# A change to a kernel

A Trainium2 kernel in raw Bass. Each change is traced through the code before it is run; then its result is given, and at the end why.

## The inputs

From the reference program:

~~~python
D_MODEL = 1024
BATCH = 1
SEQ = 256
DEPTH = 2
DEC_BATCH = 8
DEC_SEQ = 8
PAST_LEN = 2048
PAGE_SIZE = 128
D_MIX = D_MODEL
D_ATTN = D_MIX // 2
D_HG = D_MIX // 4
D_CONV = D_MIX - D_ATTN - D_HG
HEAD_DIM = 64
N_HEADS = D_ATTN // HEAD_DIM
N_KV_HEADS = 2
D_KV = N_KV_HEADS * HEAD_DIM
WINDOW = 128
ROPE_THETA = 10000.0
HG_DV = 64
HG_HEADS = D_HG // HG_DV
HG_DK = 64
D_FORGET = HG_HEADS * HG_DK
HG_CHUNK = 64
CONV_WIDTH = 3
D_IN = D_ATTN + 2 * D_KV + 2 * D_FORGET + 2 * D_HG + 3 * D_CONV
D_FF = 2816
FFN_RES_WEIGHT = 0.5
N_SUB = 3
RMS_EPS = 1e-6
NEG_BIG = -1e30
kernel_name = 'hymba_hgrn2_swa_conv_macaron_step'
F32 = jnp.float32
_drawn_inputs = setup_inputs
def setup_inputs(seed: int = 0) -> dict:
    key = jax.random.key(seed)
    ks = jax.random.split(key, 24)
    def nrm(k, shape, s):
        return jax.random.normal(k, shape, F32) * s
    win_buf = min(WINDOW, PAST_LEN)
    return {
        'x_prompt': nrm(ks[0], (BATCH, SEQ, D_MODEL), 1.0),
        'x_sample': nrm(ks[1], (DEC_BATCH, DEC_SEQ, D_MODEL), 1.0),
        'cache_k_win': nrm(ks[2], (DEPTH, DEC_BATCH, win_buf, N_KV_HEADS, HEAD_DIM), 1.0),
        'cache_v_win': nrm(ks[3], (DEPTH, DEC_BATCH, win_buf, N_KV_HEADS, HEAD_DIM), 1.0),
        'state_hgrn': nrm(ks[4], (DEPTH, DEC_BATCH, HG_HEADS, HG_DK, HG_DV), 0.5),
        'state_conv': nrm(ks[5], (DEPTH, DEC_BATCH, CONV_WIDTH - 1, D_CONV), 1.0),
        'c_prompt': nrm(ks[6], (BATCH, D_MODEL), 1.0),
        'c_sample': nrm(ks[7], (DEC_BATCH, D_MODEL), 1.0),
        'ada_w': nrm(ks[8], (DEPTH, D_MODEL, N_SUB * 3 * D_MODEL), 0.5 * D_MODEL ** -0.5),
        'ada_b': nrm(ks[9], (DEPTH, N_SUB * 3 * D_MODEL), 0.01),
        'norm_pre': 1.0 + nrm(ks[10], (DEPTH, N_SUB, D_MODEL), 0.05),
        'norm_post': 1.0 + nrm(ks[11], (DEPTH, N_SUB, D_MODEL), 0.05),
        'ffn_w_in': nrm(ks[12], (DEPTH, 2, D_MODEL, 2 * D_FF), D_MODEL ** -0.5),
        'ffn_w_out': nrm(ks[13], (DEPTH, 2, D_FF, D_MODEL), D_FF ** -0.5),
        'mix_w_in': nrm(ks[14], (DEPTH, D_MODEL, D_IN), D_MODEL ** -0.5),
        'mix_w_out': nrm(ks[15], (DEPTH, D_MIX, D_MODEL), D_MIX ** -0.5),
        'attn_sinks': nrm(ks[16], (DEPTH, N_HEADS), 0.5),
        'hgrn_lower_bounds': nrm(ks[17], (DEPTH, D_FORGET), 0.5),
        'hgrn_gnorm': 1.0 + nrm(ks[18], (DEPTH, HG_DV), 0.05),
        'conv_w': nrm(ks[19], (DEPTH, CONV_WIDTH, D_CONV), CONV_WIDTH ** -0.5),
    }
def setup_inputs(seed=0):
    import zlib
    import numpy as np
    out = dict(_drawn_inputs(seed))
    spreads = {}
    factors = {}
    for name, (base, spread) in spreads.items():
        noise = np.random.default_rng([zlib.crc32(name.encode()), seed]).standard_normal(out[name].shape)
        drawn = base * np.exp(spread * noise) if base else spread * noise
        out[name] = __import__('jax').numpy.asarray(drawn.astype(out[name].dtype))
    for name, factor in factors.items():
        out[name] = (out[name] * factor).astype(out[name].dtype)
    return out
~~~

## The kernel

This version passes the check below. Parts that the changes do not touch are left out, as marked.

~~~python
from contextlib import ExitStack
import numpy as np
import concourse.bass as bass
from concourse import mybir
F32 = mybir.dt.float32
F32R = mybir.dt.float32r
ACT = mybir.ActivationFunctionType
ALU = mybir.AluOpType
AX = mybir.AxisListType
P = 128
D = 1024
KT = D // P
# ... lines 13 to 26 left out
IT_IN, IT_OUT, IT_MI, IT_MO = 11, 4, 5, 2
W_IN, W_OUT = KT * 256, (FT // 2) * 256
OFF_F0I = 0
OFF_F0O = OFF_F0I + IT_IN
OFF_MI = OFF_F0O + IT_OUT
OFF_MO = OFF_MI + IT_MI
OFF_F1I = OFF_MO + IT_MO
OFF_F1O = OFF_F1I + IT_IN
# ... lines 35 to 40 stand in the diff
DIAG = -1
LEVELS = [0, 1, 2, DIAG, 3, 4, 5]
NL = len(LEVELS)
NLS = 4
CH = 64
# ... lines 46 to 52 left out
C_RS = C_SQ + NB
NC_ = C_RS + T
R_AB, R_PRE, R_POST, R_SINK, R_SINKS, R_GN, R_CW = 0, 72, 96, 120, 128, 130, 131
NR = 137
ACT_CHAIN = 7
# ... lines 58 to 64 stand in the diff
    i = np.arange(P)
    c[i, C_ID + i] = 1
    lo = i % HD < HD // 2
    c[(i + 32)[lo], C_ROT + i[lo]] = -1
    c[(i - 32)[~lo], C_ROT + i[~lo]] = 1
# ... lines 70 to 101 left out
def trunk(nc, A, O):
    ctx = ExitStack()
    with ctx:
# ... lines 105 to 186 left out
        s_first = [sem(f"s_first{i}") for i in range(START)]
# ... lines 188 to 260 left out
        def _(sp):
# ... lines 262 to 266 left out
            for u in range(START):
                if u == START - 1:
                    sp.wait_ge(s_part, 2)
                sp.dma_start(first[u], ADA[(DEPTH - 1) * UNITS + U_C + 4 + u]).then_inc(s_first[u], 16)
# ... lines 271 to 278 left out
            def unit(l, u):
                conditioning(START + l * UNITS + u, ADA[l * UNITS + u])
            def ffn_in(l, f, off, uoff):
                def both(it):
                    for slot in (0, 1):
                        weights(l * ITS + off + it, slot, WIN_[(l * 2 + f) * 2 * IT_IN + it * 2 + slot], W_IN)
                both(0)
# ... lines 286 to 291 stand in the diff
                        unit(l, uoff + 1 + it)
            def ffn_out(l, f, off, uoff):
                with sp.Fori(0, IT_OUT) as it:
                    for slot in (0, 1):
                        weights(l * ITS + off + it, slot, WOUT[(l * 2 + f) * 2 * IT_OUT + it * 2 + slot], W_OUT)
                    if uoff is not None:
                        unit(l, uoff + it)
            with sp.Fori(0, DEPTH) as l:
                ffn_in(l, 0, OFF_F0I, U_A)
                ffn_out(l, 0, OFF_F0O, U_B)
# ... lines 302 to 308 stand in the diff
                        sp.dma_start(vc[:], A["v"][l]).then_inc(s_cache, 16)
                        sp.dma_start(s0[:], A["s"][l]).then_inc(s_cache, 16)
# ... lines 311 to 319 stand in the diff
            for k in range(0, KT, 2):
                sp.wait_ge(s_x, KT * 3 * DEPTH + k + 2)
                sp.dma_start(O["x"][:, k:k + 2, :], x[:, k:k + 2, :]).then_inc(s_out, 16)
            sp.wait_ge(s_out, 16 * (KT // 2 + 7 * DEPTH))
            sp.wait_ge(s_st, 32 * DEPTH)
        @block.tensor
        def _(pe):
# ... lines 327 to 332 left out
            def partial(u, src=None):
                if src is None:
                    pe.wait_ge(s_ada[0], 16 * (u - START + 1))
                    pe.wait_ge(s_ada[1], 16 * (u - START + 1))
                    src = first[6]
                else:
                    pe.wait_ge(s_first[u], 16)
                pe.wait_ge(s_adp, u + 1)
                for i in (0, 1):
                    for j in range(4):
                        k = 2 * j + i
                        last = mm(PS[32 * j:32 * j + 32, 6, 0:256], cT[:, k, :], src[:, k * 256:(k + 1) * 256],
                                  start=(i == 0), stop=(i == 1))
                last.then_inc(s_part, 1)
            def summed(u):
                pe.wait_ge(s_adp, u + 2)
                pe.wait_ge(s_mod, u + 1)
                for i in (0, 1):
                    last = mm(PS[:, 7, 16 * i:16 * i + NS], adp[:, i * P:(i + 1) * P], sel, start=True, stop=True)
                last.then_inc(s_adt, 1)
# ... lines 353 to 355 left out
            def pair(slot, bank, norm=None, hook=None):
                if norm is not None:
                    pe.wait_ge(s_hls, norm + 1)
                for t in (0, 1):
                    for k in range(KT):
                        if norm is not None and t == 0:
# ... lines 362 to 376 left out
            def ffn_in(l, f, off, uoff):
                if uoff is not None:
                    u0 = START + l * UNITS + uoff
                    partial(u0)
                def body(it, n=None):
                    g = l * ITS + off + it
# ... lines 383 to 394 stand in the diff
                    body(it)
                if uoff is not None:
                    summed(u0 + IT_IN)
            def ffn_out(l, f, off, uoff):
                pe.wait_ge(s_hl, (2 * l + f) * IT_IN + (FT // 2 + 1) // 2 + 1)
                hold(pe)
                with pe.Fori(0, IT_OUT) as it:
                    g = l * ITS + off + it
                    if uoff is not None:
                        partial(START + l * UNITS + uoff + it)
# ... lines 405 to 415 left out
                    if uoff is not None:
                        summed(START + l * UNITS + uoff + it)
            def turn(src, bank, done):
                for t in range(3):
                    for a in (0, 1):
                        w = P if t < 2 else NB * TS
                        out = PS[0:w, bank + t // 2, (t % 2) * 256 + a * P:(t % 2) * 256 + (a + 1) * P]
# ... lines 423 to 429 stand in the diff
                    partial(u)
            def rotated(tiles):
                for n, t in enumerate(tiles):
                    last = mm(PS[:, 4 + n, 0:T], rotm, z[:, t, :], start=True, stop=True)
# ... lines 434 to 437 left out
                    last = nc.tensor.transpose(PS[0:w, 5, t * P:(t + 1) * P], z[:, Z_V, t * P:t * P + w], ident)
                last.then_inc(ev["vtp"], 1)
            def mixer(l):
                pe.wait_ge(ev["kh"], l + 1)
# ... lines 442 to 448 stand in the diff
                n = 0
                for a in (0, 1):
                    for cp in range(3):
                        bank = 2 - 2 * (n % 2)
# ... lines 453 to 469 left out
                        if n == 2:
                            pe.wait_ge(ev["kt"], l + 1)
                            hold(pe)
                            for c2 in (0, 1):
                                for b in (0, 1):
                                    for c in (0, 1):
                                        rows = slice(64 * c, 64 * c + 64)
                                        last = mm(PS[:, 4 + c, c2 * 256 + b * P:c2 * 256 + (b + 1) * P],
# ... lines 478 to 485 stand in the diff
                for t in range(NG):
                    for n in (0, 1):
                        rows = slice(64 * n, 64 * n + 64)
# ... lines 489 to 495 stand in the diff
                hold(pe)
                for c in range(5):
                    rows = slice(64 * (c % 2), 64 * (c % 2) + 64)
                    for a in (0, 1):
# ... lines 500 to 503 left out
                            mm(PS[:, 4 + c % 2, col:col + CH], DS[:, d // 2, d % 2, a, :],
                               eb[:, a * T + c * CH:a * T + (c + 1) * CH], start=True, stop=False)
                        for e in (0, 1):
                            last = mm(PS[64 * e:64 * e + 64, 4 + c % 2, col:col + CH],
# ... lines 508 to 514 stand in the diff
                for a in (0, 1):
                    for b in range(NB):
                        for e in (0, 1):
                            rows = slice(64 * e, 64 * e + 64)
# ... lines 519 to 534 left out
                hold(pe)
                for a in (0, 1):
                    for e in (0, 1):
                        h = 2 * a + e
# ... lines 539 to 545 stand in the diff
                for b in range(NB):
                    for n in (0, 1):
                        rows = slice(64 * n, 64 * n + 64)
                        q = qs[rows, b, :]
# ... lines 550 to 553 left out
                last.then_inc(ev["ss"], 1)
                pe.wait_ge(ev["exn"], l + 1)
                pe.wait_ge(ev["orr"], l + 1)
                for n in (0, 1):
# ... lines 558 to 564 stand in the diff
                for n in (0, 1):
                    last = mm(PS[64 * n:64 * n + 64, 0, :], va[:, 0, 64 * n:64 * n + 64], PT[:, n, :],
                              start=True, stop=True)
                last.then_inc(ev["pv"], 1)
                pe.wait_ge(ev["ssd"], l + 1)
                pe.wait_ge(ev["ssd2"], l + 1)
                for s in range(4):
                    kb, n = s // 2, s % 2
                    for t in range(NG):
# ... lines 574 to 580 stand in the diff
                    for kb in (0, 1):
                        last = mm(PS[64 * n:64 * n + 64, 1, :], va[:, kb, 64 * n:64 * n + 64], PT[:, 2 * kb + n, :],
                                  start=(kb == 0), stop=(kb == 1))
                last.then_inc(ev["pv"], 1)
                pe.wait_ge(ev["sexn"], l + 1)
                for n in (0, 1):
                    for g in (0, 1):
                        c0 = (2 * n + g) * P
# ... lines 589 to 595 stand in the diff
                    rows = slice(64 * n, 64 * n + 64)
                    mm(PS[rows, 2, 0:256], va[0:64, 2, rows], PN[:, 256 * n:256 * (n + 1)], start=True, stop=True)
                    for b in range(NB):
                        c0 = (b // 4) * P + 32 * (b % 4)
# ... lines 600 to 607 stand in the diff
            for u in range(START):
                partial(u, first[u])
                if u:
                    summed(u - 1)
            summed(START - 1)
            with pe.Fori(0, DEPTH) as l:
# ... lines 614 to 620 stand in the diff
                    pe.wait_ge(s_za, 5 * l + it + 1)
                    pair(0, 0, 3 * l + 1 if it == 0 else None)
                    if it == 2:
                        pe.wait_ge(s_za, 5 * l + 3)
# ... lines 625 to 628 left out
                        pe.wait_ge(s_zd, 5 * l + 4)
                        pe.wait_ge(ev["it"], l + 1)
                        rotated((Z_K, Z_A))
                    if it == 4:
# ... lines 633 to 646 stand in the diff
                    if it == 0:
                        pe.wait_ge(ev["mixl"], 3 * (l + 1))
                    else:
# ... lines 650 to 664 stand in the diff
                x_stats(3 * l + 3)
        @block.scalar
        def _(act):
            a_ = nc.scalar.activation
# ... lines 669 to 673 left out
            def ada_copy(u):
                act.wait_ge(s_part, u + 2)
                act.wait_ge(s_adt, u + 1)
                a_(adp[:], PS[:, 6, 0:256], ACT.Copy).then_inc(s_adp, 1)
# ... lines 678 to 693 left out
            def x_norm(n, m):
                for k in range(KT):
                    act.wait_ge(s_mt, KT * n + k + 1)
                    a_(hmh[:, k, 0:TP], sq[:, k, 0:TP], ACT.Identity, bias=mod[m][:, 8 + k, 0:1]).then_inc(s_hmh, 1)
                    if k == 0:
                        act.wait_ge(s_ms, n + 1)
                        a_(seq(hmh[:]), pre[:], ACT.Copy).then_inc(s_hms, 1)
            def y_norm(n, bank):
                rms(bank, rst2[:], s_pr, 1.0 / D, s_pst, n + 1)
            def squares(out_tiles, bank, pair_):
                act.wait_ge(s_acc, pair_ + 1)
                a_(sq[:, 0:2, :], PS[:, bank:bank + 2, 0:T], ACT.Square).then_inc(s_sqd, 1)
# ... lines 706 to 712 stand in the diff
                    i = (2 * l + f) * IT_IN + it
                    act.wait_ge(s_used[0], g + 2)
                    act.wait_ge(s_uread, i + 1)
                    a_(sg, PS[:, 0:2, 0:T], ACT.Silu).then_inc(s_gread, 1)
                    hi_split(0, g + 1, width)
                    if uoff is not None:
                        ada_copy(u0 + 1 + it)
                    hi_split(1, g + 1, width)
                    act.wait_ge(s_uread, i + 2)
                    a_(hh[:, bass.ds(it * 2, 2), :], hf, ACT.Copy).then_inc(s_hh, 1)
                with act.Fori(0, IT_IN - 1) as it:
                    body(it, W_IN)
                body(IT_IN - 1, W_OUT)
            def ffn_out(l, f, off, uoff, n):
                exp_set()
                def body(it, width, end=False):
# ... lines 729 to 731 left out
                    if uoff is not None:
                        ada_copy(START + l * UNITS + uoff + it)
                    act.wait_ge(s_used[1], g + 2)
                    squares(bass.ds(it * 2, 2), 4, 4 * n + it).then_inc(s_sqp, 1)
                    if not end:
                        hi_split(1, g + 1, width)
                with act.Fori(0, IT_OUT - 1) as it:
# ... lines 739 to 745 stand in the diff
                    act.wait_ge(ev["f"], l + 1)
                    a_(zf, zf, ACT.Ln).then_inc(ev["g"], 1)
                if it == 2:
                    act.wait_ge(ev["itp"], l + 1)
# ... lines 750 to 760 left out
                    act.wait_ge(ev["vtp"], l + 1)
                    a_(va[:, 0:2, :], PS[:, 5, 0:256], ACT.Copy)
                    a_(va[0:64, 2, :], PS[0:64, 5, 256:384], ACT.Copy).then_inc(ev["vt"], 1)
            def mixer(l):
# ... lines 765 to 771 stand in the diff
                act.wait_ge(ev["ob"], l + 1)
                o4 = z[:, Z_Q:Z_Q + 2, :].rearrange("p a (c t) -> p a c t", t=CH)
                a_(o4[:, :, 0:5:2, :], PS[:, 4, 0:6 * CH].rearrange("p (a c t) -> p a c t", a=2, c=3), ACT.Copy)
                a_(o4[:, :, 1:4:2, :], PS[:, 5, 0:4 * CH].rearrange("p (a c t) -> p a c t", a=2, c=2),
                   ACT.Copy).then_inc(ev["oev"], 1)
# ... lines 777 to 783 stand in the diff
                for h in range(NH):
                    last = a_(SC0[:, h, :], SC0[:, h, :], ACT.Exp, bias=mx[:, h:h + 1], accum_out=den[:, h:h + 1])
                last.then_inc(ev["exd"], 1)
# ... lines 787 to 793 stand in the diff
                for n in (0, 1):
                    for g in (0, 1):
                        i = 16 + 2 * n + g
# ... lines 797 to 823 stand in the diff
            a_(cT[:, :, 0:NS], cT[:, :, 0:NS], ACT.Silu).then_inc(s_c, 1)
            act.wait_ge(ev["lbd"], 1)
            exp_set()
            a_(lbt[:, 0:DEPTH, :], lbt[:, 0:DEPTH, :], ACT.Exp).then_inc(ev["lbe"], 1)
# ... lines 828 to 830 left out
            for u in range(START):
                ada_copy(u)
# ... lines 833 to 839 left out
            with act.Fori(0, DEPTH) as l:
                ch.base, ch.n = l * ACT_CHAIN, 0
                hi_split(0, l * ITS, W_IN)
                ada_copy(START + l * UNITS + U_A)
                x_norm(3 * l, 2)
                hi_split(1, l * ITS, W_IN)
# ... lines 846 to 854 stand in the diff
                        silu_set()
                    act.wait_ge(s_used[0], g + 2)
                    a_(z[:, 4 * it:4 * it + 2, :], PS[:, 0:2, 0:T],
# ... lines 858 to 864 stand in the diff
                mixer(l)
                act.wait_ge(ev["dss"], l + 1)
                for e in (0, 1):
                    act.dma_start(O["sp"][l, e],
# ... lines 869 to 877 left out
                act.dma_start(O["conv"][l], cso[:]).then_inc(s_out, 16)
                for it in range(IT_MO):
                    g = l * ITS + OFF_MO + it
                    n = 12 * l + 4 + 2 * it
# ... lines 882 to 898 stand in the diff
                ffn_out(l, 1, OFF_F1O, None, 3 * l + 2)
                y_norm(3 * l + 2, 0)
                x_rms(3 * l + 3)
                assert ch.n == ACT_CHAIN, ch.n
        @block.vector
        def _(dve):
# ... lines 905 to 911 left out
            def mod_out(u, m, j, bias):
                dve.wait_ge(s_adt, u + 2)
                src = PS[:, 7, 0:32].rearrange("p (i s) -> p i s", i=2)[:, :, 0:NS]
                tt(mod[m][:, bass.ds(j, 2), :], src, bias.unsqueeze(2).to_broadcast([P, 2, NS]), ALU.add)\
                    .then_inc(s_mod, 1)
            def ready(u):
                dve.wait_ge(s_mod, u + 2)
            def group_bias(m, j):
                return par[:, bass.ds(R_AB + 24 * m + j, 2)]
# ... lines 921 to 928 left out
            def x_norm(n, m):
                dve.wait_ge(s_r, n + 1)
                def scaled(k):
                    stt(sq[:, k, 0:TP], x[:, k, 0:TP], mod[m][:, 16 + k, 0:1], rst[:, 0:TP],
                        ALU.mult, ALU.mult).then_inc(s_mt, 1)
                def low(k):
                    dve.wait_ge(s_hmh, KT * n + k + 1)
                    dve.wait_ge(s_mt, KT * n + k + 1)
                    stt(hml[:, k, 0:TP], sq[:, k, 0:TP], mod[m][:, 8 + k, 0:1], hmh[:, k, 0:TP].bitcast(F32),
                        ALU.add, ALU.subtract).then_inc(s_hml, 1)
                scaled(0)
                dve.wait_ge(s_pre, 2 * n + 1)
                done = ch.mark(tt(pre[:], pre[:], rst[:, TP:T].rearrange("p (b t) -> p b t", t=TS).unsqueeze(1)
                                  .to_broadcast([P, KT, NB, TS]), ALU.mult))
                scaled(1)
                ch.wait(done)
                tt(pre[:], pre[:], by_seq(mod[m], 8), ALU.add).then_inc(s_ms, 1)
                low(0)
                scaled(2)
                dve.wait_ge(s_hms, n + 1)
                dve.wait_ge(s_ms, n + 1)
                tt(seq(hml[:]), pre[:], seq(hmh[:].bitcast(F32)), ALU.subtract).then_inc(s_hls, 1)
                for k in range(1, KT):
                    if k + 2 < KT:
                        scaled(k + 2)
                    low(k)
# ... lines 955 to 979 left out
            def ffn_in(l, f, off, uoff, m):
                if uoff is not None:
                    u0 = START + l * UNITS + uoff
                def body(it, width):
                    g = l * ITS + off + it
                    i = (2 * l + f) * IT_IN + it
                    lo_split(0, g + 1, width)
                    dve.wait_ge(s_used[1], g + 2)
                    dve.wait_ge(s_gread, i + 2)
                    dve.wait_ge(s_hl, i + 1)
                    tt(hf, sg, PS[:, 2:4, 0:T], ALU.mult).then_inc(s_uread, 1)
                    if uoff is not None:
                        mod_out(u0 + it, m, 2 * it, group_bias(m, 2 * it))
                    lo_split(1, g + 1, width)
                    dve.wait_ge(s_hh, i + 1)
                    dve.wait_ge(s_uread, i + 2)
                    tt(hl[:, bass.ds(it * 2, 2), :], hf, hh[:, bass.ds(it * 2, 2), :].bitcast(F32),
                       ALU.subtract).then_inc(s_hl, 1)
                with dve.Fori(0, IT_IN - 1) as it:
                    body(it, W_IN)
                body(IT_IN - 1, W_OUT)
                if uoff is not None:
                    mod_out(u0 + IT_IN, m, 2 * IT_IN, group_bias(m, 2 * IT_IN))
            def ffn_out(l, f, off, uoff, m, sub, n):
                ready(START + l * UNITS + (U_A if f == 0 else U_C) + 11)
# ... lines 1005 to 1009 left out
                def body(it, width, end=False):
# ... lines 1011 to 1013 left out
                    if uoff is not None and not end:
                        mod_out(START + l * UNITS + uoff + it, 1, 2 * it, group_bias(1, 2 * it))
# ... lines 1016 to 1019 left out
                    body(it, W_OUT)
                body(IT_OUT - 1, W_IN if uoff is not None else 0, True)
                if uoff is not None:
                    it = IT_OUT - 1
# ... lines 1024 to 1031 stand in the diff
                if it == 0:
                    dve.wait_ge(s_za, 5 * l + 2)
                    ch.link(ts(zf, zf, 1.0, None, ALU.add))
                    ch.link(v.reciprocal(zf, zf))
                    for a in (0, 1):
# ... lines 1037 to 1081 left out
            def mixer(l):
                dve.wait_ge(ev["rp"], 3 * l + 3)
                n = 0
                for a in (0, 1):
                    for cp in range(3):
# ... lines 1087 to 1091 left out
                            tt(am[rows, e, 0:w * CH], PS[rows, 2 - 2 * (n % 2) + e, 0:w * CH], gram[rows, 0:w * CH],
                               ALU.mult).then_inc(ev["am"], 1)
                        for e in (0, 1):
                            dve.wait_ge(ev["am"], 12 * l + 2 * n + e + 1)
                            v.tensor_reduce(AT[rows, 2 * a + e, cp, :],
# ... lines 1097 to 1104 stand in the diff
                    last = tt(DS[:, :, c], PS[:, 4 + c, :].rearrange("p (c a v) -> p c a v", c=2, a=2),
                              bd.unsqueeze(1).unsqueeze(1).to_broadcast([P, 2, 2, P]), ALU.mult)
                ch.link(last)
                for c in range(1, 4):
                    d, b = DS[:, c // 2, c % 2], DS[:, (c - 1) // 2, (c - 1) % 2]
# ... lines 1110 to 1118 left out
                              par[:, R_SINKS:R_SINKS + 2].unsqueeze(2).unsqueeze(3).to_broadcast([P, 2, 2, 1]))
                dve.wait_ge(ev["sc"], l + 1)
                for i in range(4):
                    last = stt(SC1[:, 2 * i:2 * i + 2, 0:256], PS[:, i, :].rearrange("p (h k) -> p h k", h=2), SCALE,
                               mskp.unsqueeze(1).to_broadcast([P, 2, 256]), ALU.mult, ALU.add)
# ... lines 1124 to 1131 stand in the diff
                    rows = slice(64 * e, 64 * e + 64)
                    o = z[rows, Z_Q:Z_Q + 2, TP:T]
                    last = tt(o, o, PS[rows, e, 0:128].rearrange("p (a t) -> p a t", a=2), ALU.add)
                last.then_inc(ev["oev"], 1)
                dve.wait_ge(ev["sc0"], l + 1)
# ... lines 1137 to 1148 left out
                   ALU.mult).then_inc(ev["exn"], 1)
                dve.wait_ge(ev["dsm"], l + 1)
                dve.wait_ge(ev["sd"], l + 1)
                for a in (0, 1):
                    last = tt(s0[:, a], s0[:, a], PS[:, a, :].rearrange("p (b v) -> p b v", v=64), ALU.add)
# ... lines 1154 to 1160 stand in the diff
                               msks, ALU.mult, ALU.add)
                last.then_inc(ev["ssd2"], 1)
                dve.wait_ge(ev["ssd2"], l + 1)
                v.tensor_reduce(mx[:, 16:20], SS.rearrange("p n g k -> p (n g) k"), AX.X, ALU.max, negate=True)\
                    .then_inc(ev["sex"], 1)
                zo, zr = z[:, Z_Q:Z_Q + 2, :], z[:, Z_I:Z_I + 2, :]
# ... lines 1167 to 1173 stand in the diff
                tt(s3, s3, den[:, 16:20].unsqueeze(2).to_broadcast([P, 4, 192]), ALU.mult).then_inc(ev["sexn"], 1)
                dve.wait_ge(ev["oh"], l + 1)
                dve.wait_ge(ev["og"], l + 1)
                tt(hml[:, 4:6, :], zo, hmh[:, 4:6, :].bitcast(F32), ALU.subtract).then_inc(ev["mixl"], 1)
                dve.wait_ge(ev["cst"], l + 1)
                tt(hml[:, 6:8, :], z[:, Z_CC:Z_CC + 2, :], hmh[:, 6:8, :].bitcast(F32),
                   ALU.subtract).then_inc(ev["mixl"], 1)
                for blk in (0, 1):
# ... lines 1182 to 1193 stand in the diff
            for d in range(1, DEPTH):
                ch2.link(tt(lbt[:, 2, :], lbt[:, 2, :], lb2[:, d, :], ALU.max))
            tt(lbt[:, 0:DEPTH, :], lb2[:], lbt[:, 2:3, :].to_broadcast([P, DEPTH, 2]), ALU.subtract)\
                .then_inc(ev["lbd"], 1)
            dve.wait_ge(ev["lbe"], 1)
# ... lines 1199 to 1209 left out
            for u in range(START):
                mod_out(u, 2, 8 + 2 * u, par2[:, DEPTH - 1, R_AB + 56 + 2 * u:R_AB + 58 + 2 * u])
            ready(START - 1)
            scale_ready(2, par2[:, DEPTH - 1, :]).then_inc(ev["gs"], 1)
            dve.wait_ge(ev["gs"], 1)
            with dve.Fori(0, DEPTH) as l:
# ... lines 1216 to 1220 left out
                x_norm(3 * l, 2)
                lo_split(1, l * ITS, W_IN)
                ffn_in(l, 0, OFF_F0I, U_A, 0)
                ffn_out(l, 0, OFF_F0O, U_B, 0, 0, 3 * l)
                y_norm(3 * l, 0)
# ... lines 1226 to 1231 stand in the diff
                    dve.wait_ge(s_used[1], g + 2)
                    v.tensor_copy(z[:, 4 * it + 2:4 * it + 4, :], PS[:, 2:4, 0:T]).then_inc(s_zd, 1)
                    if it == 3:
# ... lines 1235 to 1241 stand in the diff
                    forget(l, it)
                mixer(l)
                ready(START + l * UNITS + U_B + 11)
                gate_ready(1, 1, 1.0)
                scale_ready(1, par).then_inc(ev["gs"], 1)
                dve.wait_ge(ev["gs"], 3 * l + 3)
                ch.link(v.memset(acc[:], 0.0))
                for it in range(IT_MO):
                    g = l * ITS + OFF_MO + it
# ... lines 1251 to 1267 stand in the diff
                assert ch.n == DVE_CHAIN, ch.n
        @block.gpsimd
        def _(pool):
            g_ = nc.gpsimd
            tt = g_.tensor_tensor
# ... lines 1273 to 1439 left out
~~~

## The check

Each version is built for the chip and then run in the instruction-level simulator with its race detector on. The run must end, and the outputs must be finite and agree with the reference within bounds. A version can fail by a data race, a semaphore race, a deadlock, NaN or inf, wrong values, a read of memory that it has not written, or a refusal by the build. The simulator fills memory that was never written with NaN and refuses most reads of bytes that still belong to an earlier tile.

## Change 1, to the kernel above

~~~diff
--- before.py
+++ after.py
@@ -35,6 +35,7 @@
 ITS = OFF_F1O + IT_OUT
 START = 8
 UNITS = 36
+U_MIX = 23
 U_A, U_B, U_C = 0, 12, 24
 Z_F, Z_Q, Z_I, Z_K, Z_V, Z_A, Z_CC, Z_CH, Z_G, Z_B = 0, 2, 4, 6, 7, 8, 12, 14, 16, 18
 NZ = 20
@@ -58,7 +59,7 @@
 DVE_CHAIN = 45
 POOL_CHAIN = 13
 SUMMED = 5
-MIXER_UNITS = 15
+MIXER_UNITS = 13
 SEG = TP + 2 + NB * (TS + 2)
 def constants():
     c = np.zeros((P, NC_), np.float32)
@@ -286,6 +287,9 @@
                 if uoff is not None:
                     unit(l, uoff)
                     unit(l, uoff + 1)
+                else:
+                    for s in range(MIXER_UNITS - 4, MIXER_UNITS):
+                        unit(l, U_MIX + s)
                 with sp.Fori(1, IT_IN) as it:
                     both(it)
                     if uoff is not None:
@@ -302,7 +306,10 @@
                 for it in range(IT_MI):
                     for slot in (0, 1):
                         weights(l * ITS + OFF_MI + it, slot, MIN_[l * 2 * IT_MI + it * 2 + slot], W_IN)
-                    unit(l, U_B + 4 + it)
+                    if it == 0:
+                        unit(l, U_B + 4)
+                        unit(l, U_B + 5)
+                    unit(l, U_B + 6 + it)
                     if it == 0:
                         sp.wait_ge(s_used[1], l * ITS + OFF_MI + 1)
                         sp.dma_start(kc[:, :, 0:WIN], A["k"][l]).then_inc(s_cache, 16)
@@ -311,9 +318,9 @@
                 for it in range(IT_MO):
                     for slot in (0, 1):
                         weights(l * ITS + OFF_MO + it, slot, MOUT[l * 2 * IT_MO + it * 2 + slot], W_IN)
-                    for s in range(MIXER_UNITS):
+                    for s in range(MIXER_UNITS - 4):
                         if (s > 0) == it:
-                            unit(l, U_B + 9 + s)
+                            unit(l, U_MIX + s)
                 ffn_in(l, 1, OFF_F1I, None)
                 ffn_out(l, 1, OFF_F1O, None)
             sp.wait_ge(s_xs, 3 * DEPTH + 1)
@@ -383,12 +390,16 @@
                     split_ready(0, g)
                     pe.wait_ge(s_gread, (2 * l + f) * IT_IN + it + 1)
                     pair(0, 0, n)
+                    if uoff is None and n is not None:
+                        between(l, MIXER_UNITS - 1)
                     if uoff is not None:
                         summed(u0 + it)
                         partial(u0 + 1 + it)
                     split_ready(1, g)
                     pe.wait_ge(s_uread, (2 * l + f) * IT_IN + it + 1)
                     pair(1, 2)
+                    if uoff is None and n is not None:
+                        between(l, MIXER_UNITS)
                 body(0, 3 * l + 2 * f)
                 hold(pe)
                 with pe.Fori(1, IT_IN) as it:
@@ -423,7 +434,7 @@
                         last = nc.tensor.transpose(out, src(a)[:, t * P:t * P + w], ident)
                 last.then_inc(done, 1)
             def between(l, s):
-                u = START + l * UNITS + U_B + 9 + s
+                u = START + l * UNITS + U_MIX + s
                 if s:
                     summed(u - 1)
                 if s < MIXER_UNITS:
@@ -442,7 +453,6 @@
                 pe.wait_ge(ev["sn"], 3 * l + 3)
                 pe.wait_ge(ev["vt"], l + 1)
                 turn(lambda a: z[:, Z_F + a, :], 4, ev["ktp"])
-                between(l, 0)
                 pe.wait_ge(ev["z0"], l + 1)
                 pe.wait_ge(s_za, 5 * l + 6)
                 pe.wait_ge(s_zd, 5 * l + 6)
@@ -478,8 +488,8 @@
                                                   ktok[rows, c2, b * P:(b + 1) * P], vtok[rows, c2, b * P:(b + 1) * P],
                                                   start=True, stop=True)
                             last.then_inc(ev["ds"], 1)
-                        if n in (3, 5):
-                            between(l, n // 2)
+                        if n == 4:
+                            between(l, 0)
                 pe.wait_ge(ev["rp"], 3 * l + 3)
                 pe.wait_ge(ev["am"], 12 * (l + 1))
                 hold(pe)
@@ -489,7 +499,7 @@
                         last = mm(PS[:, 2 * n + t // 2, (t % 2) * 256:(t % 2 + 1) * 256],
                                   z[rows, Z_A + t, P:TP], z[rows, Z_K, 0:TP], start=True, stop=True)
                 last.then_inc(ev["sc"], 1)
-                between(l, 3)
+                between(l, 1)
                 pe.wait_ge(ev["dss"], l + 1)
                 pe.wait_ge(ev["at"], 12 * (l + 1))
                 pe.wait_ge(ev["ebq"], l + 1)
@@ -508,7 +518,7 @@
                                       vtok[rows, c // 2, a * P + 64 * e:a * P + 64 * e + 64],
                                       AT[rows, 2 * a + e, c // 2, :], start=(c in (0, 4)), stop=True)
                 last.then_inc(ev["ob"], 1)
-                between(l, 4)
+                between(l, 2)
                 pe.wait_ge(s_cache, 48 * (l + 1))
                 pe.wait_ge(ev["scd"], 3 * l + 1)
                 hold(pe)
@@ -539,7 +549,7 @@
                         last = mm(PS[64 * e:64 * e + 64, a, :], ktok[0:64, 2, 64 * h:64 * h + 64],
                                   vm[:, h].rearrange("p b v -> p (b v)"), start=True, stop=True)
                 last.then_inc(ev["dsm"], 1)
-                between(l, 5)
+                between(l, 3)
                 pe.wait_ge(ev["scd"], 3 * l + 3)
                 pe.wait_ge(ev["qk"], l + 1)
                 hold(pe)
@@ -558,7 +568,7 @@
                     for t in range(NG):
                         last = nc.tensor.transpose(PS[:, 4 + n, t * P:(t + 1) * P], SC0[:, NG * n + t, 0:P], ident)
                 last.then_inc(ev["pt"], 1)
-                between(l, 6)
+                between(l, 4)
                 pe.wait_ge(ev["s0n"], l + 1)
                 pe.wait_ge(ev["ptd"], 3 * l + 1)
                 hold(pe)
@@ -574,7 +584,7 @@
                         last = nc.tensor.transpose(PS[:, 2 + s, t * P:(t + 1) * P],
                                                    SC1[:, NG * n + t, kb * P:(kb + 1) * P], ident)
                 last.then_inc(ev["pt"], 1)
-                between(l, 7)
+                between(l, 5)
                 pe.wait_ge(ev["ptd"], 3 * l + 2)
                 hold(pe)
                 for n in (0, 1):
@@ -589,7 +599,7 @@
                         nc.tensor.transpose(PS[:, 4, c0:c0 + P], SS[:, n, g, 0:WIN], ident)
                         last = nc.tensor.transpose(PS[0:64, 5, c0:c0 + P], SS[:, n, g, WIN:192], ident)
                 last.then_inc(ev["pt"], 1)
-                between(l, 8)
+                between(l, 6)
                 pe.wait_ge(ev["ptd"], 3 * l + 3)
                 hold(pe)
                 for n in (0, 1):
@@ -600,8 +610,6 @@
                         last = mm(PS[rows, 2, c0:c0 + 32], vc[:, b, rows], PC[:, 256 * n + c0:256 * n + c0 + 32],
                                   start=False, stop=True, skip_group_check=True)
                 last.then_inc(ev["pv"], 1)
-                between(l, 9)
-                between(l, 10)
             pe.wait_ge(s_c, 1)
             pe.wait_ge(s_load, 16 * 4)
             x_stats(0)
@@ -614,7 +622,10 @@
                 ffn_in(l, 0, OFF_F0I, U_A)
                 ffn_out(l, 0, OFF_F0O, U_B)
                 y_stats(3 * l, 0)
+                partial(START + l * UNITS + U_B + 4)
                 x_stats(3 * l + 1)
+                summed(START + l * UNITS + U_B + 4)
+                partial(START + l * UNITS + U_B + 5)
                 for it in range(IT_MI):
                     g = l * ITS + OFF_MI + it
                     split_ready(0, g)
@@ -633,14 +644,16 @@
                         pe.wait_ge(ev["sn"], 3 * l + 2)
                         rotated((Z_A + 3,))
                         values(l)
-                    partial(START + l * UNITS + U_B + 4 + it)
+                    if it == 0:
+                        summed(START + l * UNITS + U_B + 5)
+                    partial(START + l * UNITS + U_B + 6 + it)
                     split_ready(1, g)
                     pe.wait_ge(s_zd, 5 * l + it + 1)
                     pair(1, 2)
                     if it == 3:
                         pe.wait_ge(ev["sn"], 3 * l + 1)
                         rotated((Z_A + 1, Z_A + 2))
-                    summed(START + l * UNITS + U_B + 4 + it)
+                    summed(START + l * UNITS + U_B + 6 + it)
                 mixer(l)
                 for it in range(IT_MO):
                     g = l * ITS + OFF_MO + it
@@ -650,15 +663,17 @@
                         pe.wait_ge(s_sqp, 12 * l + 6)
                     split_ready(0, g)
                     pair(0, 0)
-                    between(l, MIXER_UNITS - 4 + 2 * it)
+                    between(l, MIXER_UNITS - 6 + 2 * it)
                     split_ready(1, g)
                     if it == 1:
                         pe.wait_ge(s_sqp, 12 * l + 7)
                     pair(1, 2)
-                    between(l, MIXER_UNITS - 3 + 2 * it)
+                    if it < IT_MO - 1:
+                        between(l, MIXER_UNITS - 5 + 2 * it)
                 y_stats(3 * l + 1, 4)
-                between(l, MIXER_UNITS)
+                between(l, MIXER_UNITS - 3)
                 x_stats(3 * l + 2)
+                between(l, MIXER_UNITS - 2)
                 ffn_in(l, 1, OFF_F1I, None)
                 ffn_out(l, 1, OFF_F1O, None)
                 y_stats(3 * l + 2, 0)
@@ -706,7 +721,9 @@
                 return a_(y[:, out_tiles, :], PS[:, bank:bank + 2, 0:T], ACT.Copy)
             def ffn_in(l, f, off, uoff):
                 silu_set()
-                if uoff is not None:
+                if uoff is None:
+                    copy_u(l, MIXER_UNITS - 1)
+                else:
                     u0 = START + l * UNITS + uoff
                 def body(it, width):
                     g = l * ITS + off + it
@@ -739,7 +756,7 @@
                     body(it, W_OUT)
                 body(IT_OUT - 1, W_IN if uoff is not None else 0, True)
             def copy_u(l, s):
-                ada_copy(START + l * UNITS + U_B + 9 + s)
+                ada_copy(START + l * UNITS + U_MIX + s)
             def forget(l, it):
                 zf = z[:, Z_F:Z_F + 2, :]
                 if it == 1:
@@ -765,7 +782,7 @@
                 act.wait_ge(ev["ktp"], l + 1)
                 a_(ktok[:, 0:2, :], PS[:, 4, 0:512], ACT.Copy)
                 a_(ktok[0:64, 2, :], PS[0:64, 5, 0:256], ACT.Copy).then_inc(ev["kt"], 1)
-                for s in range(4):
+                for s in range(2):
                     copy_u(l, s)
                 act.wait_ge(ev["cv"], l + 1)
                 a_(hmh[:, 6:8, :], z[:, Z_CC:Z_CC + 2, :], ACT.Copy).then_inc(ev["cst"], 1)
@@ -777,7 +794,7 @@
                 act.wait_ge(ev["ex"], 2 * l + 1)
                 for h in range(NH):
                     a_(SC1[:, h, :], SC1[:, h, :], ACT.Exp, bias=mx[:, 8 + h:9 + h], accum_out=den[:, 8 + h:9 + h])
-                copy_u(l, 4)
+                copy_u(l, 2)
                 act.wait_ge(ev["oev"], 2 * (l + 1))
                 a_(z[:, Z_I:Z_I + 2, :], z[:, Z_Q:Z_Q + 2, :], ACT.Square).then_inc(ev["osq"], 1)
                 act.wait_ge(ev["ex"], 2 * l + 2)
@@ -787,7 +804,7 @@
                 act.wait_ge(ev["ost"], l + 1)
                 ch.link(a_(z[:, Z_I:Z_I + 2, :], PS[:, 4:6, 0:T], ACT.Ln, bias=EPS, scale=1.0 / HD))
                 a_(z[:, Z_I:Z_I + 2, :], z[:, Z_I:Z_I + 2, :], ACT.Exp, scale=-0.5).then_inc(ev["orr"], 1)
-                copy_u(l, 5)
+                copy_u(l, 3)
                 act.wait_ge(ev["pt"], 3 * l + 1)
                 a_(PT[:, 0:2, :], PS[:, 4:6, :], ACT.Copy).then_inc(ev["ptd"], 1)
                 act.wait_ge(ev["sex"], l + 1)
@@ -797,27 +814,25 @@
                         last = a_(SS[:, n, g, :], SS[:, n, g, :], ACT.Exp, bias=mx[:, i:i + 1],
                                   accum_out=den[:, i:i + 1])
                 last.then_inc(ev["exd"], 1)
-                copy_u(l, 6)
+                copy_u(l, 4)
                 act.wait_ge(ev["og"], l + 1)
                 a_(hmh[:, 4:6, :], z[:, Z_Q:Z_Q + 2, :], ACT.Copy).then_inc(ev["oh"], 1)
                 act.wait_ge(ev["pv"], 3 * l + 1)
                 a_(hmh[:, 0:4, 0:P], PS[:, 0, :].rearrange("p (a t) -> p a t", a=4), ACT.Copy).then_inc(ev["pvd"], 1)
                 act.wait_ge(ev["pt"], 3 * l + 2)
                 a_(PT[:, :, :], PS[:, 2:6, :], ACT.Copy).then_inc(ev["ptd"], 1)
-                copy_u(l, 7)
+                copy_u(l, 5)
                 act.wait_ge(ev["pt"], 3 * l + 3)
                 a_(PC, PS[:, 4, :], ACT.Copy)
                 a_(PN, PS[0:64, 5, :], ACT.Copy).then_inc(ev["ptd"], 1)
                 act.wait_ge(ev["pv"], 3 * l + 2)
                 a_(hmh[:, 0:4, P:TP], PS[:, 1, :].rearrange("p (a t) -> p a t", a=4), ACT.Copy).then_inc(ev["pvd"], 1)
-                copy_u(l, 8)
+                copy_u(l, 6)
                 act.wait_ge(ev["pv"], 3 * l + 3)
                 for a in range(4):
                     last = a_(hmh[:, a, TP:T].rearrange("p (b t) -> p b t", t=TS),
                               PS[:, 2, 0:256].rearrange("p (b a t) -> p a b t", a=4, t=TS)[:, a], ACT.Copy)
                 last.then_inc(ev["pvd"], 1)
-                copy_u(l, 9)
-                copy_u(l, 10)
             act.wait_ge(s_load, 16 * 4)
             act.wait_ge(ev["kvo"], 1)
             silu_set()
@@ -846,9 +861,11 @@
                 ffn_in(l, 0, OFF_F0I, U_A)
                 ffn_out(l, 0, OFF_F0O, U_B, 3 * l)
                 y_norm(3 * l, 0)
+                ada_copy(START + l * UNITS + U_B + 4)
                 hi_split(1, l * ITS + OFF_MI, W_IN)
                 x_rms(3 * l + 1)
                 x_norm(3 * l + 1, 0)
+                ada_copy(START + l * UNITS + U_B + 5)
                 for it in range(IT_MI):
                     g = l * ITS + OFF_MI + it
                     if 4 * it == Z_G:
@@ -858,7 +875,7 @@
                        {Z_F: ACT.Exp, Z_G: ACT.Silu}.get(4 * it, ACT.Copy),
                        scale=-1.0 if 4 * it == Z_F else 1.0).then_inc(s_za, 1)
                     hi_split(0, g + 1, W_IN)
-                    ada_copy(START + l * UNITS + U_B + 4 + it)
+                    ada_copy(START + l * UNITS + U_B + 6 + it)
                     hi_split(1, g + 1, W_IN)
                     forget(l, it)
                 exp_set()
@@ -882,17 +899,18 @@
                     act.wait_ge(s_used[0], g + 2)
                     squares(slice(4 * it, 4 * it + 2), 0, n).then_inc(s_sqp, 1)
                     hi_split(0, g + 1, W_IN)
-                    copy_u(l, MIXER_UNITS - 4 + 2 * it)
+                    copy_u(l, MIXER_UNITS - 6 + 2 * it)
                     act.wait_ge(s_used[1], g + 2)
                     squares(slice(4 * it + 2, 4 * it + 4), 2, n + 1).then_inc(s_sqp, 1)
                     if it < IT_MO - 1:
                         hi_split(1, g + 1, W_IN)
-                        copy_u(l, MIXER_UNITS - 3 + 2 * it)
+                        copy_u(l, MIXER_UNITS - 5 + 2 * it)
                 y_norm(3 * l + 1, 4)
-                copy_u(l, MIXER_UNITS - 1)
+                copy_u(l, MIXER_UNITS - 3)
                 hi_split(1, l * ITS + OFF_F1I, W_IN)
                 x_rms(3 * l + 2)
                 x_norm(3 * l + 2, 1)
+                copy_u(l, MIXER_UNITS - 2)
                 act.wait_ge(s_out, 16 * 7 * (l + 1))
                 act.wait_ge(s_st, 32 * (l + 1))
                 ffn_in(l, 1, OFF_F1I, None)
@@ -1024,8 +1042,8 @@
                     mod_out(START + l * UNITS + uoff + it, 1, 2 * it, group_bias(1, 2 * it))
             def between(l, s):
                 if s:
-                    m, j = (1, 18 + 2 * (s - 1)) if s <= 3 else (2, 2 * (s - 4))
-                    mod_out(START + l * UNITS + U_B + 9 + s - 1, m, j, group_bias(m, j))
+                    m, j = (1, 22) if s == 1 else (2, 2 * (s - 2))
+                    mod_out(START + l * UNITS + U_MIX + s - 1, m, j, group_bias(m, j))
             def forget(l, it):
                 zf = z[:, Z_F:Z_F + 2, :]
                 zq1 = z[:, Z_Q:Z_Q + 2, :].rearrange("p a t -> p (a t)")
@@ -1097,8 +1115,6 @@
                                             am[rows, e, 0:w * CH].rearrange("p (i t) -> p t i", t=CH),
                                             AX.X, ALU.add).then_inc(ev["at"], 1)
                         n += 1
-                        if n in (3, 5):
-                            between(l, n // 2)
                 dve.wait_ge(ev["at"], 12 * (l + 1))
                 dve.wait_ge(ev["ds"], l + 1)
                 for c in (0, 1):
@@ -1124,8 +1140,8 @@
                 last.then_inc(ev["scd"], 1)
                 dve.wait_ge(ev["scd"], 3 * l + 1)
                 v.tensor_reduce(mx[:, 8:16], SC1, AX.X, ALU.max, negate=True).then_inc(ev["ex"], 1)
-                between(l, 3)
-                between(l, 4)
+                between(l, 1)
+                between(l, 2)
                 dve.wait_ge(ev["obk"], l + 1)
                 dve.wait_ge(ev["oev"], 2 * l + 1)
                 for e in (0, 1):
@@ -1154,7 +1170,7 @@
                 last.then_inc(ev["s0n"], 1)
                 tt(SC1[:, :, 0:256], SC1[:, :, 0:256], den[:, 8:16].unsqueeze(2).to_broadcast([P, 8, 256]),
                    ALU.mult).then_inc(ev["ssd"], 1)
-                between(l, 5)
+                between(l, 3)
                 dve.wait_ge(ev["ss"], l + 1)
                 for n in (0, 1):
                     last = stt(SS[:, n, :, 0:192], PS[:, 2 + n, 0:384].rearrange("p (g k) -> p g k", g=2), SCALE,
@@ -1167,7 +1183,7 @@
                 dve.wait_ge(ev["orr"], l + 1)
                 ch.link(stt(zo, zo, par[:, R_GN:R_GN + 1], zr, ALU.mult, ALU.mult))
                 tt(zo, zo, z[:, Z_G:Z_G + 2, :], ALU.mult).then_inc(ev["og"], 1)
-                between(l, 6)
+                between(l, 4)
                 dve.wait_ge(ev["exd"], 2 * l + 2)
                 ch.link(v.reciprocal(den[:, 16:20], den[:, 16:20]))
                 s3 = SS.rearrange("p n g k -> p (n g) k")[:, :, 0:192]
@@ -1182,12 +1198,10 @@
                     dve.wait_ge(ev["pvd"], 3 * l + blk + 1)
                     tt(hml[:, 0:4, blk * P:(blk + 1) * P], PS[:, blk, :].rearrange("p (a t) -> p a t", a=4),
                        hmh[:, 0:4, blk * P:(blk + 1) * P].bitcast(F32), ALU.subtract)
-                    between(l, 7 + blk)
+                    between(l, 5 + blk)
                 dve.wait_ge(ev["pvd"], 3 * l + 3)
                 tt(seq(hml[:, 0:4, :]), PS[:, 2, 0:256].rearrange("p (b a t) -> p a b t", a=4, t=TS),
                    seq(hmh[:, 0:4, :].bitcast(F32)), ALU.subtract).then_inc(ev["mixl"], 1)
-                between(l, 9)
-                between(l, 10)
             dve.wait_ge(s_load, 16 * 4)
             ch2 = Chain(dve, s_pch2, 0)
             ch2.link(v.tensor_copy(lbt[:, 2, :], lb2[:, 0, :]))
@@ -1226,6 +1240,7 @@
                 sum_squares(3 * l + 1)
                 lo_split(1, l * ITS + OFF_MI, W_IN)
                 x_norm(3 * l + 1, 0)
+                mod_out(START + l * UNITS + U_B + 4, 1, 8, group_bias(1, 8))
                 for it in range(IT_MI):
                     g = l * ITS + OFF_MI + it
                     lo_split(0, g + 1, W_IN)
@@ -1235,7 +1250,9 @@
                         sines(l, 0)
                     if it == 4:
                         sines(l, 2)
-                    mod_out(START + l * UNITS + U_B + 4 + it, 1, 8 + 2 * it, group_bias(1, 8 + 2 * it))
+                    if it == 0:
+                        mod_out(START + l * UNITS + U_B + 5, 1, 10, group_bias(1, 10))
+                    mod_out(START + l * UNITS + U_B + 6 + it, 1, 12 + 2 * it, group_bias(1, 12 + 2 * it))
                     lo_split(1, g + 1, W_IN)
                     if it == 3:
                         sines(l, 1)
@@ -1251,17 +1268,20 @@
                     n = 12 * l + 4 + 2 * it
                     add_squares(n)
                     lo_split(0, g + 1, W_IN)
-                    between(l, MIXER_UNITS - 4 + 2 * it)
+                    between(l, MIXER_UNITS - 6 + 2 * it)
                     add_squares(n + 1)
-                    between(l, MIXER_UNITS - 3 + 2 * it)
                     if it < IT_MO - 1:
+                        between(l, MIXER_UNITS - 5 + 2 * it)
                         lo_split(1, g + 1, W_IN)
                 y_norm(3 * l + 1, 1)
                 sum_squares(3 * l + 2)
                 lo_split(1, l * ITS + OFF_F1I, W_IN)
+                between(l, MIXER_UNITS - 3)
+                x_norm(3 * l + 2, 1)
+                between(l, MIXER_UNITS - 2)
+                between(l, MIXER_UNITS - 1)
+                ffn_in(l, 1, OFF_F1I, None, 2)
                 between(l, MIXER_UNITS)
-                x_norm(3 * l + 2, 1)
-                ffn_in(l, 1, OFF_F1I, None, 2)
                 ffn_out(l, 1, OFF_F1O, None, 2, 2, 3 * l + 2)
                 y_norm(3 * l + 2, 2)
                 sum_squares(3 * l + 3)
~~~

### Trace

**Step 1. Hunks in order.**
- Constants: `U_MIX = 23`, and `MIXER_UNITS` goes from 15 to 13.
- SP: `ffn_in` without `uoff` loads mixer units 9..12 after `both(0)`. The MI loop loads `U_B+4`, `U_B+5`, then `U_B+6+it`. The MO loop loads only s = 0..8. These touch `first[6]` and `s_ada`.
- PE: `ffn_in` gains `between(l,12)` after `pair(0,…)` and `between(l,13)` after `pair(1,2)`. The mixer calls are renumbered, with one at `n == 4`, and the last two are removed. `partial(16)`, `summed(16)` and `partial(17)` surround `x_stats(3l+1)`. The MO numbers change, and 10 and 11 surround `x_stats(3l+2)`. These touch banks 6 and 7, `s_part` and `s_adt`.
- ACT: `ada_copy`/`copy_u` calls move to match, touching `adp` and `s_adp`. One sits at the top of `ffn_in` f=1.
- DVE: `between` gets a new (m, j) map, and `mod_out` calls move, touching `mod[1]`, `mod[2]` and `s_mod`. The last one follows `ffn_in`.

**Step 2. Is every unit 0..35 handled once, in order, on four engines?**
SP: `ffn_in` f=0 gives 0..11 and `ffn_out` gives 12..15. MI trip 0 gives 16, 17, 18, and trips 1..4 give 19..22. In MO, `(s > 0) == it` gives s=0 (23) on trip 0 and s=1..8 (24..31) on trip 1. The new `else` gives s=9..12 (32..35).
PE partials: 16, 17, 18..22, then 23 at `n == 4`, 24..29 through `between` 1..6, 30 and 31 in MO trip 0, 32 in trip 1 (`13-6+2 = 9`), 33, 34, 35. `between(13)` does only `summed(35)`.
ACT: 16, 17, 18..22, s=0,1 in `range(2)`, 2..6, then 7, 8, 9, 10, 11, 12.
DVE: `mod_out` 16, 17, 18..22, then `between` 1..13 covers 23..35. All four agree.

**Step 3. Do the columns match?**
Unit 16 goes to m=1, j=8; unit 17 to j=10; `12 + 2*it` gives 12..20 for 18..22. `(1, 22) if s == 1` handles unit 23. `2 * (s - 2)` gives j=0 for unit 24 (s=2) and j=22 for unit 35 (s=13). Each is 2·(unit − group start), so no column is missed or duplicated.

**Step 4. Semaphore levels.**
`partial(u)` waits for `s_adp` u+1, the copy of u−1 with an initial one. `ada_copy(u)` waits for `s_part` u+2 and `s_adt` u+1, meaning partial(u) and summed(u−1). `summed(u)` needs copy(u) and mod_out(u−1). `mod_out(u)` waits for `s_adt` u+2. The single `adp`, bank 6 and bank 7 are therefore handed over serially. What remains is whether the positions form a cycle.

**Step 5. MI entry.**
PE runs `partial(16)` after `y_stats(3l,0)`. Its load stands behind both MI0 weight loads on SP. The body of `weights` is left out; the raw slots of the previous group were split inside `ffn_out`, whose ACT body has `if not end: hi_split(1, g + 1, width)`, so ACT waiting in `ada_copy(16)` before `hi_split(1, MI0)` does not hold up that load.
`x_stats` needs DVE `sum_squares`, which stands before any new DVE wait. `summed(16)` needs copy 16, issued before `x_rms`. `partial(17)` follows, and ACT reaches copy 17 after `x_norm`.
Trip 0: `pair(0)` needs DVE's `s_hls`. `summed(17)` needs mod_out(16), which DVE issues after `x_norm`. `partial(18)` needs unit 18, whose load follows partial 17. ACT's `hi_split(0, g+1)` needs MI1 weights, which SP issues after unit 18; that is free once partial 17 has run, before `pair(0)`. DVE waits for `s_used[1]` before mod_out(17); PE's `pair(1)` precedes `summed(18)`, which alone needs it. No cycle. Trips 1..4 keep the old one-unit shape.

**Step 6. Mixer.**
Does `n == 4` occur? The PE increment is unseen, but six passes cover 4 whether counted 0..5 or 1..6. ACT waits at copy 1 for partial 1 after `sc`, where the old copy 3 also waited for the partial after `sc`. Before that point PE needs `kt`, which ACT increments earlier, and `am`, which DVE increments without the removed waits.
DVE `between(1)` needs `summed(0)`, issued after `sc`. `between(2)` needs `summed(1)` after `ob`, which itself needs mod_out(0), the call just before. Later places shift uniformly by two on three engines. Dropping 9 and 10 on all three leaves no orphan wait: MO's `between(7)` needs copy 6 and mod_out(5), both inside the mixer.

**Step 7. MO and the loads moved behind F1I0.**
Trip 1 PE blocks at `between(9)` for unit 32, which is behind F1I0 slots 0 and 1. Slot 1 needs MO1's raw slot split: ACT `hi_split(1, g+1)` on trip 0, and DVE `lo_split(1, g+1)` on trip 0 after `between(8)`. DVE's `between(8)` needs `summed(7)`, which PE issues after trip 0's `pair(1,2)`. All precede PE trip 1, so the load proceeds.
`between(10)` needs copy 9 (ACT trip 1) and mod_out(8) (DVE trip 1 `between(9)`). DVE waits for `summed(9)` after `sum_squares`, so `x_stats` is not starved. `between(11)` needs copy 10, after `y_norm`.

**Step 8. FFN 1.**
ACT sits in `copy_u(l,12)` until `partial(35)`, after PE `pair(0)`. Could `pair(0)` need ACT work behind it? `hi_split(0, F1I0)` ran in MO trip 1, `hi_split(1)` before `x_rms`, and `hmh` in `x_norm`; all are earlier. `summed(34)` needs copy 11 (before `ffn_in`) and mod_out(33) (`between(11)`).
F1I1 weights follow unit 35, whose load needs partial 34, before `pair(0)`. After `pair(1)`, `summed(35)` needs copy 12 and mod_out(34), which DVE does before its `ffn_in`. DVE mod_out(35) comes after `ffn_in`; the only next user of bank 7 waits for `s_mod`, and `ready(… U_C … + 11)` in `ffn_out` follows.
The call is guarded by `n is not None`, so only trip 0 runs it.

**Step 9. Memory hazards.**
The x_stats bank is unseen. In unchanged text `partial(u0)` follows `x_stats` with only `s_ada` and `s_adp` waits, while ACT may still read the statistics, and the old `summed(35)`/`mod_out` overlapped `x_stats`. The PSUM page of the Trainium skill makes two engines in one bank and quadrant at once an error, so banks 6 and 7 would already have collided; the new neighbours add no bank sharing.
`mod[1]` columns 16..23 are complete before `ready(… U_B + 11)`, since unit 23 is `between(1)` inside the mixer. Late writes hit `mod[2]`, while `x_norm(3l+2,1)` reads `mod[1]`. ACT last read the old `mod[2]` shifts in `x_norm(3l,2)`, and DVE's `low` waited on `s_hmh`.
The `par` reload is unseen, so its order against the now later `group_bias(2, 22)` cannot be closed from printed lines. DVE's `Chain` counts do not change, since `mod_out` has no link.

**Step 10. Forecast.**
The riskiest new access is unit 32's load behind F1I0; trip 0's `lo_split(1, g + 1, W_IN)` closes it. The residual risk lies in the unseen bodies of `weights`, `conditioning` and the `par` load. Counts, columns and order agree, so a pass is expected.

Verdict before the run: it passes the check (chance of passing: 86 in 100).

### Result

The version passed the check.

## Why change 1 passed

A near version deadlocked:

~~~text
DeadlockException: Deadlock detected!
simulate(): machine quiescent with 11 timeline(s) still parked — deadlock:
  Core 0: ACT waits for SP, SP waits for PE, PE waits for DVE, DVE waits for ACT.
  The program has branches, so an instruction said to be still to come may never run.
  Core 0: ACT is stuck at I-4127 (EventSemaphore, just before kernel.py:685): s_raw0 (Sem111) is 352 and must be >= 368. SP I-87 (DMACopy, kernel.py:279) adds 16 on each pass of its loop, and SP is stuck in that loop at I-5808; 12 more instructions would add to it.
[cut]
~~~

From that version to this one:

~~~diff
--- before.py
+++ after.py
@@ -288,4 +288,7 @@
                     unit(l, uoff)
                     unit(l, uoff + 1)
+                else:
+                    for s in range(MIXER_UNITS - 4, MIXER_UNITS):
+                        unit(l, U_MIX + s)
                 with sp.Fori(1, IT_IN) as it:
                     both(it)
@@ -316,5 +319,5 @@
                     for slot in (0, 1):
                         weights(l * ITS + OFF_MO + it, slot, MOUT[l * 2 * IT_MO + it * 2 + slot], W_IN)
-                    for s in range(MIXER_UNITS):
+                    for s in range(MIXER_UNITS - 4):
                         if (s > 0) == it:
                             unit(l, U_MIX + s)
~~~

SP is one in-order queue carrying both the weight slots and the conditioning units, so the easiest break is a weight load placed behind units that cannot yet be consumed. In MO trip 1, ACT runs `hi_split(0, g + 1, W_IN)` with group `OFF_MO + 1 + 1` = 22 for l = 0. That is F1I0, and it comes before `copy_u(l, MIXER_UNITS - 6 + 2 * it)`, copy 9 (unit 32).

Here SP loads only s = 0..8 in the MO loop. The last, unit 31, is consumed by `between(8)` in PE trip 0, so `both(0)` is reached without copy 9. Units 32..35 follow it through `for s in range(MIXER_UNITS - 4, MIXER_UNITS):`.

The near version loads s = 0..12 before `both(0)`. `partial` of unit 33 needs copy 32, which ACT reaches only after the F1I0 split. Its message fits: `s_raw0` is 352 = 22 × 16 and must be >= 368 = 23 × 16, the load of group 22. SP waits for PE, likely at unit 33 or 34. PE waits for DVE, likely in `y_stats`. DVE waits for ACT, likely in `lo_split(0, g + 1, W_IN)`.

The deciding rule, program order on each queue plus the waits, comes from the code; the message confirms it.

On a chip. No chip run of this version is shown, and a pass in the simulator leaves that open.

The trace in hindsight. Steps 7 and 8 come nearest. Step 7 sees F1I0 ahead of unit 32 and checks that F1I0's raw slot 1 is free. It never asks the opposite question: whether ACT's trip 1 split of F1I0 could starve behind units 32..35. Step 8 takes "`hi_split(0, F1I0)` ran in MO trip 1" as given. Step 2's counts (23, 24..31, then 32..35) supply the facts that close it.

Steps 5 and 7 lean on the left-out `weights` and `conditioning`. Step 9 leans on passing behaviour for banks 6 and 7 and leaves the `par` reload open; the pass settles both for the simulator only.

To carry over. When conditioning loads share an in-order DMA queue with weight loads and are moved, check that no unit ahead of a weight load needs a consumer step that itself comes after that weight's split.
